# A change to a kernel

A Trainium2 kernel in Tile for eight cores. Each change is traced through the code before it is run; then its result is given, and at the end why.

## The inputs

From the reference program:

~~~python
D_MODEL = 2048
BATCH = 1
SEQ = 256
DEPTH = 1
GRID_W = 64
CTX_LEN = 256
SSM_HEADS = 32
SSM_HEAD_DIM = 64
D_SSM = SSM_HEADS * SSM_HEAD_DIM
SSM_GROUPS = 8
D_STATE = 128
CONV_W = 5
CHUNK = 128
D_CONV_CH = D_SSM + 2 * SSM_GROUPS * D_STATE
ATTN_HEADS = 16
KV_HEADS = 4
HEAD_DIM = 128
D_ATTN = ATTN_HEADS * HEAD_DIM
D_KV = KV_HEADS * HEAD_DIM
ROPE_THETA = 10000.0
Q_BLOCK = 128
D_FF = -(-(8 * D_MODEL) // (3 * 256)) * 256
N_MOD = 6
EPS = 1e-6
PROJ_SIZES = (D_SSM, D_CONV_CH, 2 * SSM_HEADS, D_ATTN, D_KV, D_KV, 2 * D_MODEL)
D_IN = sum(PROJ_SIZES)
kernel_name = 'hybrid_ssd_gqa_prefix_dit_block'
_drawn_inputs = setup_float32
def setup_float32(seed: int = 0) -> dict:
    key = jax.random.key(0)
    ks = jax.random.split(key, 24)
    f32 = jnp.float32
    def nrm(k, shape, fan_in, gain=1.0):
        return jax.random.normal(k, shape, f32) * (gain * fan_in ** -0.5)
    dt0 = jnp.exp(jax.random.uniform(ks[9], (DEPTH, 2, SSM_HEADS), f32,
                                     minval=float(np.log(1e-3)), maxval=float(np.log(1e-1))))
    dt_bias = dt0 + jnp.log(-jnp.expm1(-dt0))
    a_log = jnp.log(jax.random.uniform(ks[10], (DEPTH, 2, SSM_HEADS), f32, minval=1.0, maxval=16.0))
    return {
        'x': jax.random.normal(ks[0], (BATCH, SEQ, D_MODEL), f32),
        'c': jax.random.normal(ks[1], (BATCH, D_MODEL), f32),
        'ctx': jax.random.normal(ks[2], (BATCH, CTX_LEN, D_MODEL), f32),
        'c_ctx': jax.random.normal(ks[3], (D_MODEL,), f32),
        'w_mod': nrm(ks[4], (DEPTH, D_MODEL, N_MOD * D_MODEL), D_MODEL, 0.5),
        'b_mod': 0.02 * jax.random.normal(ks[5], (DEPTH, N_MOD * D_MODEL), f32),
        'norm1': 1.0 + 0.05 * jax.random.normal(ks[6], (DEPTH, D_MODEL), f32),
        'w_in': nrm(ks[7], (DEPTH, D_MODEL, D_IN), D_MODEL),
        'conv_w': nrm(ks[8], (DEPTH, CONV_W, D_CONV_CH), CONV_W),
        'conv_b': 0.02 * jax.random.normal(ks[11], (DEPTH, D_CONV_CH), f32),
        'dt_bias': dt_bias,
        'a_log': a_log,
        'd_skip': 1.0 + 0.1 * jax.random.normal(ks[12], (DEPTH, SSM_HEADS), f32),
        'ssm_norm': 1.0 + 0.05 * jax.random.normal(ks[13], (DEPTH, D_SSM), f32),
        'q_norm': 1.0 + 0.05 * jax.random.normal(ks[14], (DEPTH, HEAD_DIM), f32),
        'k_norm': 1.0 + 0.05 * jax.random.normal(ks[15], (DEPTH, HEAD_DIM), f32),
        'w_ssm_br': nrm(ks[16], (DEPTH, D_SSM, D_MODEL), D_SSM),
        'w_attn_br': nrm(ks[17], (DEPTH, D_ATTN, D_MODEL), D_ATTN),
        'w_o': nrm(ks[18], (DEPTH, D_MODEL, D_MODEL), D_MODEL),
        'norm2': 1.0 + 0.05 * jax.random.normal(ks[19], (DEPTH, D_MODEL), f32),
        'w_ffn_in': nrm(ks[20], (DEPTH, D_MODEL, 2 * D_FF), D_MODEL),
        'w_ffn_out': nrm(ks[21], (DEPTH, D_FF, D_MODEL), D_FF),
    }
def setup_float32(seed=0):
    import zlib
    import numpy as np
    out = dict(_drawn_inputs(seed))
    spreads = {}
    factors = {'ctx': 3.717,
     'norm1': 4.533,
     'conv_b': 8.0,
     'd_skip': 8.0,
     'ssm_norm': 6.292,
     'q_norm': 8.0,
     'k_norm': 8.0,
     'norm2': 3.816}
    for name, (base, spread) in spreads.items():
        noise = np.random.default_rng([zlib.crc32(name.encode()), seed]).standard_normal(out[name].shape)
        drawn = base * np.exp(spread * noise) if base else spread * noise
        out[name] = __import__('jax').numpy.asarray(drawn.astype(out[name].dtype))
    for name, factor in factors.items():
        out[name] = (out[name] * factor).astype(out[name].dtype)
    return out
def setup_inputs():
    return {k: jnp.asarray(v).astype(jnp.bfloat16) for k, v in setup_float32(0).items()}
~~~

## The kernel

This version passes the check below. Parts that the changes do not touch are left out, as marked.

~~~python
import contextlib
import ml_dtypes
import numpy as np
import concourse.bass as bass
from concourse import mybir
F32 = mybir.dt.float32
BF = mybir.dt.bfloat16
F16 = mybir.dt.float16
I32 = mybir.dt.int32
AF = mybir.ActivationFunctionType
ALU = mybir.AluOpType
C8 = ("core_a", "core_b", "hbm")
GROUPS = [list(range(8))]
EPS = 1e-6
KB = 1024
# ... lines 16 to 40 left out
def kernel(tc, ins, outs):
    nc = tc.nc
    out = outs[0]
    V, S, G, T, Q = nc.vector, nc.scalar, nc.gpsimd, nc.tensor, nc.sync
# ... lines 45 to 48 left out
    pidv = nc.vector.partition_id()
# ... lines 50 to 67 left out
    with tc.sbuf_pool(name="w", bufs=1) as wp, tc.sbuf_pool(name="act", bufs=1) as ap, \
            tc.sbuf_pool(name="tmp", bufs=2) as tp, tc.psum_pool(name="pmm", bufs=4) as pm, \
            tc.psum_pool(name="ptr", bufs=2) as pt, tc.psum_pool(name="psm", bufs=2) as ps:
        def mm():
            return pm.tile([128, 512], F32, tag="mm", name="mmt")
        negh = ap.tile([128, 5], F32, name="negh")
        V.memset(negh[:, 0:4], -0.5)
        V.memset(negh[:, 4:5], -1.0)
        def rsq(o, i, n):
            w = o.shape[-1]
            V.tensor_scalar(o, i, n * EPS, None, op0=ALU.add)
            G.tensor_tensor(o, o, negh[:, 0:w], op=ALU.pow)
        def rsqv(o, i, n, sc):
            nt = tp.tile([128, 4], F32, tag="nt", name="nt")
            x, y, t = nt[:, 0:1], nt[:, 1:2], nt[:, 2:3]
            V.tensor_scalar(x, i, n * EPS, None, op0=ALU.add)
            V.tensor_scalar(y.bitcast(I32), x.bitcast(I32), 1, None, op0=ALU.logical_shift_right)
            V.tensor_scalar(y.bitcast(I32), y.bitcast(I32), -1.0, float(0x5F3759DF), op0=ALU.mult, op1=ALU.add)
            V.tensor_scalar(x, x, -0.5, None, op0=ALU.mult)
            for it_ in range(3):
                V.scalar_tensor_tensor(t, y, x, y, op0=ALU.mult, op1=ALU.mult)
                V.scalar_tensor_tensor(y if it_ < 2 else o, t, 1.5, y, op0=ALU.add, op1=ALU.mult)
            if sc != 1.0:
                V.tensor_scalar(o, o, sc, None, op0=ALU.mult)
        def sig2(o, num, th):
            V.scalar_tensor_tensor(o, th, 1.0, num, op0=ALU.add, op1=ALU.mult)
        def sm():
            return ps.tile([128, 512], F32, tag="sm", name="smt")
        sent = []
        SYNC = mybir.DependencyInfo(mybir.DependencyClass.Sync, mybir.DependencyReason.DATA)
        ET = mybir.EngineType
        def after(ins_, on):
            tc.add_manual_dep(ins_.ins, on.ins.name, SYNC, reason="pace")
        def ld(dst, src, depth=2, on=None):
            ins_ = Q.dma_start(out=dst, in_=src)
            if depth and len(sent) >= depth:
                after(ins_, sent[-depth])
            if on is not None:
                after(ins_, on)
            sent.append(ins_)
        trib = ap.tile([128, 6, 128], BF, name="trib")
        sva = wp.tile([128, 128], BF, offset=129 * KB + 512, name="sva")
        svb = wp.tile([128, 128], BF, offset=129 * KB + 768, name="svb")
        svc = wp.tile([64, 128], BF, offset=130 * KB, name="svc")
        svd = wp.tile([4, 128], BF, offset=136 * KB + 256, name="svd")
        svn = wp.tile([14, 128], BF, offset=136 * KB, name="svn")
        xc = ap.tile([128, 4, 256], BF, name="xc")
        S.dma_start(out=xc[:, 2:4, :], in_=ins["x"][0, :, :].rearrange("(t p) n -> p t n", p=128))
        S.dma_start(out=sva[0:16, :], in_=ins["c"][0, :].rearrange("(k p) -> k p", p=128))
        S.dma_start(out=sva[16:32, :], in_=ins["c_ctx"][:].rearrange("(k p) -> k p", p=128))
        S.dma_start(out=xc[:, 0:2, :], in_=ins["ctx"][0, :, :].rearrange("(t p) n -> p t n", p=128))
        S.dma_start(out=trib[:, 5, :], in_=tri_d[:, 1, :])
        S.dma_start(out=svn[0:2, :], in_=ins["norm1"][0, :].rearrange("(j p) -> j p", p=128))
        rope = ap.tile([128, 2, 128], F32, name="rope")
        dtb = ap.tile([128, 8], BF, name="dtb")
        alg = ap.tile([128, 8], BF, name="alg")
        dsk = ap.tile([128, 4], BF, name="dsk")
        qkn = ap.tile([128, 2, 128], BF, name="qkn")
        wm1 = wp.tile([128, 16, 2, 256], BF, offset=76 * KB, name="wm1")
        wmod = ins["w_mod"][0, :, :].rearrange("(k p) (i n) -> p k i n", p=128, i=6)
        win = ins["w_in"][0, :, :].rearrange("(k p) n -> p k n", p=128)
        def load_cols(dst, c0, pidexpr, n, nsplit=1, on=None, depth=4):
            st = 16 // nsplit
            for kk in range(nsplit):
# ... lines 132 to 138 stand in the diff
        with tc.manual_schedule(engines={ET.SP}):
            for kh in range(4):
                if kh == 2:
                    for j in range(2):
                        Q.dma_start(out=svn[2 + 6 * j:8 + 6 * j, :], in_=bmr[:, bass.ds(pid * 256 + 128 * j, 128)])
                for i in range(2):
                    ld(wm1[:, kh * 4:kh * 4 + 4, i, :], wmod[:, kh * 4:kh * 4 + 4, i, bass.ds(pid * 256, 256)], depth=4)
            load_cols(wx[:, :, 0:256], 2048, pid * 256, 256, 2, depth=4)
            Q.dma_start(out=svb[:], in_=ins["conv_w"][0, 0:4, :].rearrange("w (k p) -> (w k) p", p=128))
            Q.dma_start(out=svc[0:32, :], in_=ins["conv_w"][0, 4, :].rearrange("(k p) -> k p", p=128))
            Q.dma_start(out=svc[32:64, :], in_=ins["conv_b"][0, :].rearrange("(k p) -> k p", p=128))
        idb = trib[:, 5, :]
        tri = ap.tile([128, 4, 128], F32, name="tri")
        idf = tri[:, 3, :]
        onesf = tri[:, 2, :]
        oneb = ap.tile([128, 128], BF, name="oneb")
        anegt = ap.tile([128, 8], F32, name="anegt")
        qks = ap.tile([128, 2, 128], F32, name="qks")
        ssq = ap.tile([128, 4], F32, name="ssq")
        ssg = ap.tile([128, 8, 4], F32, name="ssg")
        rx = ap.tile([128, 4], F32, name="rx")
        rdh = wp.tile([128, 4, 2, 128], BF, offset=125 * KB + 512, name="rdh")
        junk = wp.tile([128, 256], F32, offset=124 * KB + 512, name="junk")
        svx = wp.tile([128, 130], F32, offset=130 * KB + 256, name="svx")
        svy = ap.tile([128, 196], F32, name="svy")
        ssmn = ap.tile([128, 2], F32, name="ssmn")
        cvw = ap.tile([128, 6, 4], F32, name="cvw")
        bmodt = ap.tile([128, 6, 2], F32, name="bmodt")
        bmod = bmodt[:].rearrange("p i j -> p (i j)")
        norm2 = svy[:, 192:194]
        cs = ap.tile([128, 16, 4], BF, name="cs")
        cf = ap.tile([128, 16, 2], F32, name="cf")
        ce = ap.tile([128, 2, 32], F32, name="ce")
        mb = ap.tile([128, 2, 2, 2], F32, name="mb")
        hS = wp.tile([128, 2, 2, 256], BF, offset=127 * KB + 512, name="hS")
        hTj = [wp.tile([128, 8, 256], BF, offset=(108 + 4 * j) * KB + 128, name=f"hTx{j}") for j in range(2)]
        hTc = wp.tile([128, 8, 512], BF, offset=116 * KB + 128, name="hTc")
        xT = ap.tile([128, 2, 2, 128], BF, name="xT")
        manual = contextlib.ExitStack()
        manual.enter_context(tc.manual_schedule(engines={ET.DVE, ET.PE, ET.Activation, ET.SP}))
        if True:
            for i in (2, 3, 0, 1):
                V.scalar_tensor_tensor(junk[:], xc[:, i, :], 1.0, xc[:, i, :], op0=ALU.mult, op1=ALU.mult, accum_out=ssq[:, i:i + 1])
            ccf = Gathers([ssg[:], hTj[0][:], hTj[1][:], hTc[:]])
            ccf.allgather(ssg[:], ssq[:])
            svp = pt.tile([128, 1024], BF, tag="tr", name="svp")
            T.transpose(svp[:, 0:32], sva[0:32, :], idb[0:32, 0:32])
            V.tensor_copy(svx[:, 0:32], svp[:, 0:32])
            S.activation(ce[:, 0, :], svx[:, 0:32], AF.Tanh, scale=0.5)
            V.tensor_scalar(ce[:, 1, :], svx[:, 0:32], 0.5, None, op0=ALU.mult)
            sig2(cf[:].rearrange("p k t -> p t k"), ce[:, 1, :].rearrange("p (t k) -> p t k", t=2), ce[:, 0, :].rearrange("p (t k) -> p t k", t=2))
            V.tensor_copy(cs[:, :, 0:2], cf[:])
            V.tensor_tensor(cs[:, :, 2:4], cf[:], cs[:, :, 0:2], op=ALU.subtract)
            norm1 = svx[:, 32:34]
            V.reduce_sum(rx[:], ssg[:].rearrange("p r f -> p f r"), axis=mybir.AxisListType.X)
            V.tensor_scalar(rx[:], rx[:], 1.0 / 2048, EPS, op0=ALU.mult, op1=ALU.add)
            G.tensor_tensor(rx[:], rx[:], negh[:, 0:4], op=ALU.pow)
            mp1 = sm()
            trj = [mm(), mm()]
            def mod1(kh):
                for i in range(2):
# ... lines 200 to 222 left out
            warm = sm()
            for n in range(22):
                T.matmul(warm[:, 0:128], idb, idb, start=True, stop=True)
            V.tensor_copy(svx[:, 32:46], svp[:, 32:46])
            V.tensor_copy(bmodt[:], svx[:, 34:46].rearrange("p (j i) -> p i j", j=2))
            V.tensor_reduce(mb[:].rearrange("p i j t -> p (i j) t"), mp1[:, 0:64].rearrange("p (h g v t) -> p g t h v", h=4, g=4, v=2), op=ALU.add, axis=mybir.AxisListType.XY)
            V.tensor_tensor(mb[:], mb[:], bmod[:, 0:4].rearrange("p (i j) -> p i j", i=2).unsqueeze(3).to_broadcast([128, 2, 2, 2]), op=ALU.add)
            for j in range(2):
                V.tensor_scalar(mb[:, 1, j, :], mb[:, 1, j, :], 1.0, norm1[:, j:j + 1], op0=ALU.add, op1=ALU.mult)
            for n in range(2):
                lo = 256 - 256 * n
                S.activation(hS[:, n, 0, :], trj[0][:, lo:lo + 256], AF.Identity, scale=mb[:, 1, 0, n:n + 1], bias=mb[:, 0, 0, n:n + 1])
                hdone = V.tensor_scalar(hS[:, n, 1, :], trj[1][:, lo:lo + 256], mb[:, 1, 1, n:n + 1], mb[:, 0, 1, n:n + 1], op0=ALU.mult, op1=ALU.add)
                if n == 0:
                    for j in range(2):
                        ccf.send(hTj[j][:], hS[:, 0, j, :])
                else:
                    ccf.send(hTc[:], hS[:, 1, :, :].rearrange("p j t -> p (j t)"))
            ccf.wait()
            ccf.close()
            S.copy(xT[:].rearrange("p a b c -> p (a b c)"), xTp[:, 0:512])
            svq = pt.tile([128, 1024], BF, tag="tr", name="svq")
            T.transpose(svq[:, 0:128], svb[:], idb)
            T.transpose(svq[:, 128:192], svc[:], idb[0:64, 0:64])
            V.tensor_copy(svy[:, 0:192], svq[:, 0:192])
            cvs = svy[:, 0:192].rearrange("p (w k) -> p w k", k=32)
            V.tensor_scalar(cvw[:, :, 0:2], cvs[:, :, bass.ds(pidv * 2, 2)], 0.5, None, op0=ALU.mult)
            V.tensor_scalar(cvw[:, :, 2:4], cvs[:, :, 16:32].rearrange("p w (g k) -> p w g k", g=2)[:, :, :, bass.ds(pidv, 1)].rearrange("p w g k -> p w (g k)"), 0.5, None, op0=ALU.mult)
        def hk(k, lo, n):
            if lo < 256:
                return hTc[:, k // 2, (k % 2) * 256 + lo:(k % 2) * 256 + lo + n]
            return hTj[k % 2][:, k // 2, lo - 256:lo - 256 + n]
        load_cols(wx[:, :, 256:384], 4096, pid * 128, 128, on=hdone)
        load_cols(wx[:, :, 384:512], 5120, pid * 128, 128)
        Q.dma_start(out=trib[:, 0, :], in_=tri_d[:, 0, :])
        Q.dma_start(out=dtb[:], in_=ins["dt_bias"][0, :, :].flatten().partition_broadcast(128))
        Q.dma_start(out=alg[:], in_=ins["a_log"][0, :, :].flatten().partition_broadcast(128))
        ld(wdt[:], win[:, :, 6144:6208], depth=2)
        load_cols(wz[:, :, :], 0, pid * 256, 256, 2)
        load_cols(wqkv[:, :, 256:384], 8256, pid * 512 - (pid // 2) * 896, 128)
        ld(rope[:], rope_d[:], depth=4)
        Q.dma_start(out=qkn[:, 0, :], in_=ins["q_norm"][0, :].partition_broadcast(128))
        Q.dma_start(out=qkn[:, 1, :], in_=ins["k_norm"][0, :].partition_broadcast(128))
        wg = wp.tile([128, 16, 512], BF, offset=76 * KB, name="wg")
        load_cols(wg[:, :, 0:256], 9280, pid * 256, 256, 2)
        Q.dma_start(out=dsk[:], in_=ins["d_skip"][0, :].partition_broadcast(128))
        Q.dma_start(out=svd[0:2, :], in_=ins["norm2"][0, :].rearrange("(j p) -> j p", p=128))
        Q.dma_start(out=svd[2:4, :], in_=ins["ssm_norm"][0, :].rearrange("(j p) -> j p", p=128))
        load_cols(wqkv[:, :, 0:256], 6208, pid * 256, 256, 2)
        load_cols(wg[:, :, 256:512], 11328, pid * 256, 256, 2)
        wsab = wp.tile([128, 2, 16, 256], BF, offset=92 * KB + 128, name="wsab")
        wsb, wab = wsab[:, 0, :, :], wsab[:, 1, :, :]
        def ld_br(parts, on=None):
            for pt_ in parts:
                nm, w, kh = ("w_ssm_br", "w_attn_br")[pt_ // 2], (wsb, wab)[pt_ // 2], pt_ % 2
                ld(w[:, kh * 8:kh * 8 + 8, :], ins[nm][0, kh * 1024:kh * 1024 + 1024, :].rearrange("(k p) n -> p k n", p=128), depth=4, on=on)
        def ld_mod2():
            for i in range(4):
                for kh in range(2):
                    ld(wm2[i][:, kh * 8:kh * 8 + 8, :], wmod[:, kh * 8:kh * 8 + 8, 2 + i, bass.ds(pid * 256, 256)], depth=4)
        G.memset(trib[:, 4, :], 1.0)
        G.tensor_tensor(trib[:, 2, :], trib[:, 4, :], trib[:, 0, :], op=ALU.subtract)
# ... lines 285 to 291 stand in the diff
        avh = ap.tile([128, 2, 4, 8], BF, name="avh")
        dec = ap.tile([128, 80], F32, name="dec")
        dtw = ap.tile([128, 4, 8], F32, name="dtw")
        xtk = ap.tile([128, 4, 256], BF, name="xtk")
        btk = ap.tile([128, 4, 128], BF, name="btk")
        xk = ap.tile([128, 2, 256], BF, name="xk")
        zs = ap.tile([128, 2, 256], BF, name="zs")
        hst = ap.tile([128, 4, 256], BF, name="hst")
        M = ap.tile([128, 4, 512], BF, tag="Mx", bufs=1, name="M")
        vt = ap.tile([128, 4, 128], BF, name="vt")
        qT = ap.tile([128, 2, 4, 128], BF, name="qT")
        kT = ap.tile([128, 2, 512], BF, name="kT")
        yT = ap.tile([128, 2, 2, 128], BF, name="yT")
        oT = ap.tile([128, 512], BF, name="oT")
        mx = ap.tile([128, 4], F32, name="mx")
        sme = ap.tile([128, 4], F32, name="sme")
        sg = ap.tile([128, 4, 256], F32, name="sg")
        m2 = ap.tile([128, 4, 2], F32, name="m2")
        gt1h = ap.tile([128, 2], F32, name="gt1h")
        a2 = ap.tile([128, 2], F32, name="a2")
        gdg = tp.tile([128, 2, 128], F32, tag="t1k", bufs=3, name="gdg")
        ysa = ap.tile([128, 4], F32, name="ysa")
        xas = [ap.tile([128, 2, 129], BF, name=f"xa{i}") for i in range(2)]
        ssG = [ap.tile([8, 128], F32, name=f"ssG{i}") for i in range(2)]
        t = {}
        def hb4(a):
            return a.unsqueeze(2).to_broadcast([128, 4, 64])
        def x4(a):
            return a.rearrange("p (h q) -> p h q", h=4)
        def xs_mm(ch, t0, ks=range(16)):
            if (ch, t0) not in t:
                t[ch, t0] = mm()
            for k in ks:
                T.matmul(t[ch, t0][:, 0:256], wx[:, k, ch * 128:(ch + 1) * 128], hk(k, t0, 256), start=(k == 0), stop=(k == 15))
        def conv(ch, t0):
            def cw(w):
                return cvw[:, w, ch:ch + 1]
            u = t[ch, t0][:, 0:256]
            acc = tp.tile([128, 256], F32, tag="cv", bufs=4, name="acc")
            us = wp.tile([128, 256], F32, offset=(129 + (ch * 2 + t0 // 256) % 3) * KB + 512, name=f"us{ch}{t0}")
            S.activation(acc[:], u, AF.Identity, scale=cw(2), bias=cvw[:, 5, ch:ch + 1])
            S.copy(us[:], u)
            for w in (0, 1, 3, 4):
                d = w - 2
                o0, o1 = max(0, -d), 256 - max(0, d)
                V.scalar_tensor_tensor(acc[:, o0:o1], us[:, o0 + d:o1 + d], cw(w), acc[:, o0:o1], op0=ALU.mult, op1=ALU.add)
            t["conv"] = (ch, t0, acc)
        def conv2(c):
            ch, t0, acc = c
# ... lines 341 to 353 stand in the diff
            S.activation(dta[:], dta[:], AF.Ln, bias=1.0)
        def softplus2():
            V.scalar_tensor_tensor(dt[:], dt[:], 0.0, dta[:], op0=ALU.max, op1=ALU.add)
            V.tensor_tensor(av[:], dt[:], anegt[:].unsqueeze(1).to_broadcast([128, 4, 8]), op=ALU.mult)
            V.tensor_copy(avh[:, 0, :, :], av[:])
            V.tensor_tensor(avh[:, 1, :, :], av[:], avh[:, 0, :, :], op=ALU.subtract)
        def decay_mm():
            dcp = t["dc"] = sm()
            def cols(o, n):
                return dcp[:, o:o + n * 8].rearrange("p (i c) -> p i c", c=8)
            for o, m, ts, cs_ in ((cols(0, 4)[:, :, 0:4], 2, slice(0, 4), slice(0, 4)), (cols(0, 4)[:, :, 4:8], 3, slice(0, 4), slice(4, 8)),
                                  (cols(32, 2)[:, :, 0:4], 0, slice(2, 4), slice(0, 4)), (cols(32, 2)[:, :, 4:8], 1, slice(2, 4), slice(4, 8)),
                                  (cols(48, 4), 4, slice(0, 4), slice(0, 8))):
                for v in range(2):
                    T.matmul(o, trib[:, m, :], avh[:, v, ts, cs_], start=(v == 0), stop=(v == 1))
        def decay_post():
            S.activation(dec[:], t["dc"][:, 0:80], AF.Exp)
            V.tensor_tensor(dtw[:], dec[:, 0:32].rearrange("p (i c) -> p i c", i=4), dt[:], op=ALU.mult)
            V.tensor_tensor(dtw[:, 0, 0:4], dtw[:, 0, 0:4], dec[:, 56:60], op=ALU.mult)
            V.tensor_tensor(dtw[:, 1, 4:8], dtw[:, 1, 4:8], dec[:, 52:56], op=ALU.mult)
        def xb_tr():
            xtp = pt.tile([128, 1024], BF, tag="tr", name="xtp")
            for i in (2, 3, 0, 1):
                for j in range(2):
                    T.transpose(xtp[:, (i * 2 + j) * 128:(i * 2 + j + 1) * 128], fm[:, j, i * 128:(i + 1) * 128], idb)
            V.tensor_copy(xtk[:].rearrange("p a b -> p (a b)"), xtp[:])
            btp = pt.tile([128, 1024], BF, tag="tr", name="btp")
            for i in range(4):
                T.transpose(btp[:, i * 128:(i + 1) * 128], fm[:, 2, i * 128:(i + 1) * 128], idb)
            S.copy(btk[:].rearrange("p a b -> p (a b)"), btp[:, 0:512])
        def xw_pool(part):
            if part == 0:
                t["xw"] = wp.tile([128, 6, 256], BF, offset=132 * KB + 512, name="xw")
            xw = t["xw"]
            for n in range(part * 3, part * 3 + 3):
                i, d = ((0, 0), (1, 0), (0, 1), (1, 1), (2, 0), (3, 1))[n]
                (V if part else G).tensor_tensor(x4(xw[:, n, :]), x4(xtk[:, i, :]), hb4(dtw[:, i, d * 4:d * 4 + 4]), op=ALU.mult)
        def xk_pool(its):
            for it in its:
                G.tensor_tensor(x4(xk[:, it, :]), x4(xtk[:, 2 + it, :]), hb4(dsk[:]), op=ALU.mult)
        def xd_dve():
            xd = t["xd"] = wp.tile([128, 4, 256], BF, offset=136 * KB + 512, name="xd")
            for it in range(2):
                for d in range(2):
                    V.tensor_tensor(x4(xd[:, it * 2 + d, :]), x4(xtk[:, 2 + it, :]), hb4(dt[:, 2 + it, d * 4:d * 4 + 4]), op=ALU.mult)
        def g_mm():
            gp = t["gp"] = sm()
            Gm = t["Gm"] = wp.tile([128, 4, 128], BF, offset=138 * KB + 512, name="Gm")
            for it in range(2):
                T.matmul(gp[:, it * 128:(it + 1) * 128], fm[:, 2, 256 + it * 128:384 + it * 128], fm[:, 3, 256 + it * 128:384 + it * 128], start=True, stop=True)
        def g_post():
            gp, Gm = t["gp"], t["Gm"]
            for it in range(2):
                for d in range(2):
                    V.tensor_tensor(Gm[:, it * 2 + d, :], gp[:, it * 128:(it + 1) * 128], tri[:, d, :], op=ALU.mult)
        def seg_rh(n):
            it, d = n // 2, n % 2
            for v in range(2):
                rh = t["rh", n, v] = tp.tile([128, 4, 128], BF, tag=f"rh{v}", bufs=2, name="rh")
                if n == 2 and v == 0:
                    for h in range(4):
                        S.activation(rh[:, h, :], trib[:, d, :], AF.Copy, scale=av[:, 2 + it, d * 4 + h:d * 4 + h + 1])
                    continue
                (G if v and n != 3 else V).tensor_tensor(rh[:], trib[:, d, :].unsqueeze(1).to_broadcast([128, 4, 128]),
                                              avh[:, v, 2 + it, d * 4:d * 4 + 4].unsqueeze(2).to_broadcast([128, 4, 128]), op=ALU.mult)
        def seg(n):
            ep = mm()
            for v in range(2):
                T.matmul(ep[:], trib[:, 2 + n % 2, :], t["rh", n, v][:].rearrange("p a b -> p (a b)"), start=(v == 0), stop=(v == 1))
            E = t["E", n] = tp.tile([128, 512], BF, tag="E", name="E")
            S.activation(E[:], ep[:], AF.Exp)
        def seg2(n):
            V.tensor_tensor(M[:, n, :].rearrange("p (h t) -> p h t", h=4), t["E", n][:].rearrange("p (h t) -> p h t", h=4),
                            t["Gm"][:, n, :].unsqueeze(1).to_broadcast([128, 4, 128]), op=ALU.mult)
        def z_mm():
            t["z"] = mm()
            for it in range(2):
                for k in range(16):
                    T.matmul(t["z"][:, it * 256:(it + 1) * 256], hk(k, 256 + it * 128, 128), wz[:, k, :], start=(k == 0), stop=(k == 15))
        def z_post():
            ze = tp.tile([128, 512], F32, tag="t2k", bufs=2, name="ze")
            S.activation(ze[:], t["z"][:], AF.Tanh, scale=0.5)
# ... lines 436 to 460 stand in the diff
            cck.allgather(kvG[:], kvs[:])
            cck.close()
            ld_br((1, 2, 3), ks_)
            ld_mod2()
        rtab = wp.tile([128, 2, 2, 3, 128], F32, offset=8 * KB, name="rtab")
        kl = wp.tile([128, 512], F16, offset=14 * KB, name="kl")
        def rope_tab():
            V.tensor_copy(qks[:, 0, :], qkn[:, 0, :])
            V.tensor_scalar(qks[:, 1, :], qkn[:, 1, :], 128 ** 0.5, None, op0=ALU.mult)
            def af(a, f):
                return a.rearrange("p (a f c) -> p a f c", a=2, f=2)[:, :, f, :]
            for it in range(2):
                cs64 = rope[:, it, :].rearrange("p (v a c) -> p v a c", v=2, a=2)
                for h, wv in ((0, qks[:, 0, :]), (2, qks[:, 1, :])):
                    for f in range(2):
                        V.tensor_tensor(af(rtab[:, 0, it, h, :], f), cs64[:, 0], af(wv, f), op=ALU.mult)
                        V.scalar_tensor_tensor(af(rtab[:, 1, it, h, :], f), cs64[:, 1], 1.0 if f else -1.0, af(wv, 1 - f), op0=ALU.mult, op1=ALU.mult)
            S.copy(rtab[:, :, :, 1, :], rtab[:, :, :, 0, :])
        def k_copy():
            V.tensor_copy(kl[:].unsqueeze(1), t["kvG"][:, bass.ds((pidv // 2) * 2, 1), :])
        def v_copy():
            V.tensor_copy(vt[:].rearrange("p i d -> p (i d)").unsqueeze(1), t["kvG"][:, bass.ds((pidv // 2) * 2 + 1, 1), :].bitcast(BF))
        def q_mm(i, ks=range(16)):
            if ("pq", i) not in t:
                t["pq", i] = mm()
            pq = t["pq", i]
            for k in ks:
                T.matmul(pq[:, 0:256], hk(k, i * 128, 128), wqkv[:, k, 0:256], start=(k == 0), stop=(k == 15))
        def q_sq(i):
            pq = t["pq", i]
            sq3 = tp.tile([128, 2], F32, tag="sq3", name="sq3")
            rq = t["rq", i] = tp.tile([128, 2], F32, tag="rq", name="rq")
            jk = wp.tile([128, 128], BF, offset=127 * KB + 512, name=f"jk{i}")
            for h in range(2):
                S.activation(jk[:], pq[:, h * 128:(h + 1) * 128], AF.Square, accum_out=sq3[:, h:h + 1])
            G.tensor_scalar(rq[:], sq3[:], 128 * EPS, None, op0=ALU.add)
            G.tensor_tensor(rq[:], rq[:], negh[:, 0:2], op=ALU.pow)
        def kc_post(i):
            kf = t["kf", i] = tp.tile([128, 128], F32, tag="ssr", name="kf")
            V.tensor_tensor(kf[:], kl[:, i * 128:(i + 1) * 128], qks[:, 1, :], op=ALU.mult)
            S.copy(kcb[:, 0, i, :], kf[:])
        def kc_post_b(i):
            G.tensor_tensor(kcb[:, 1, i, :], t["kf", i][:], kcb[:, 0, i, :], op=ALU.subtract)
        def q_scale(i):
            tq = t["tq", i] = tp.tile([128, 3, 128], F32, tag="t15", bufs=3, name="tq")
            S.copy(tq[:, 2, :], kl[:, i * 128:(i + 1) * 128])
            for h in range(2):
                S.activation(tq[:, h, :], t["pq", i][:, h * 128:(h + 1) * 128], AF.Copy, scale=t["rq", i][:, h:h + 1])
        def qk_post_a(i):
            tq, it = t["tq", i], i - 2
            t1 = t["t1", i] = wp.tile([128, 3, 128], F32, offset=(129 + i - 2) * KB + 512 * (i - 1), name=f"t1{i}")
            t2 = t["t2", i] = tp.tile([128, 3, 128], F32, tag="t15", bufs=3, name="t2")
            V.tensor_tensor(t1[:], tq[:], rtab[:, 0, it, :, :], op=ALU.mult)
            def half(a, x):
                return a.rearrange("p h (a f c) -> p h a f c", a=2, f=2)[:, :, :, x, :]
            for hf in range(2):
                for a in range(2):
                    G.tensor_tensor(half(t2[:], hf)[:, :, a, :], half(tq[:], 1 - hf)[:, :, a, :], half(rtab[:, 1, it, :, :], hf)[:, :, a, :], op=ALU.mult)
        def qk_post_b(i):
            t1, t2, it = t["t1", i], t["t2", i], i - 2
            V.tensor_tensor(t1[:], t1[:], t2[:], op=ALU.add)
            S.copy(qkb[:, 0, it, :, :], t1[:])
# ... lines 523 to 525 left out
        def qk_tr(v):
# ... lines 527 to 535 left out
            (S.copy if v == 0 else V.tensor_copy)(kT[:, v, :], qkp[:, 0:512])
            (S.copy if v == 0 else V.tensor_copy)(qT[:, v, :, :].rearrange("p a b -> p (a b)"), qkp[:, 512:1024])
        def state_mm():
            xw = t["xw"]
            h0p = t["h0"] = mm()
# ... lines 541 to 543 left out
            sxp = t["sx"] = mm()
            T.matmul(sxp[:, 0:256], btk[:, 2, :], xw[:, 4, :], start=True, stop=True)
            T.matmul(sxp[:, 256:512], btk[:, 3, :], xw[:, 5, :], start=True, stop=True)
        def state_post():
# ... lines 548 to 551 left out
            S.copy(hst[:, 0:2, :].rearrange("p a b -> p (a b)"), h0p[:])
        def state_post2():
            htm, sxp = t["htm"], t["sx"]
            V.tensor_tensor(hst[:, 2, :], htm[:, 0, :], sxp[:, 256:512], op=ALU.add)
            V.tensor_tensor(hst[:, 3, :], htm[:, 1, :], sxp[:, 0:256], op=ALU.add)
        def y_mm(it):
            xd = t["xd"]
            yp = t["yp", it] = mm()
# ... lines 560 to 564 left out
            yo = t["yo", it] = mm()
# ... lines 566 to 573 left out
        def y_post_b(it):
            ya, yp = t["ya", it], t["yp", it]
            V.tensor_tensor(ya[:, 0, :], ya[:, 0, :], ya[:, 1, :], op=ALU.add)
            V.tensor_tensor(ya[:, 0, :], ya[:, 0, :], yp[:, 0:256], op=ALU.add)
            (V if it else G).tensor_tensor(ya[:, 0, :], ya[:, 0, :], zs[:, it, :], op=ALU.mult)
        def y_sq(it):
            ya = t["ya", it]
            S.activation(ya[:, 1, :], ya[:, 0, :], AF.Square, accum_out=ysa[:, it:it + 1])
# ... lines 582 to 609 left out
        def score(g):
# ... lines 611 to 613 left out
            sp = mm()
# ... lines 615 to 617 left out
            S.activation(P[:, g, :], sp[:], AF.Exp, bias=mx[:, g:g + 1], accum_out=sme[:, g:g + 1])
# ... lines 619 to 626 left out
        def pt_mm(g):
            P, PT, dg = t["PP"][:, 0:4, :], t["PP"][:, 4:8, :], t["dg"]
            pp = mm()
            for kt in range(4):
                T.matmul(pp[:, kt * 128:(kt + 1) * 128], P[:, g, kt * 128:(kt + 1) * 128], dg[:, g, :], start=True, stop=True)
            (S.copy if g % 2 else V.tensor_copy)(PT[:, :, g * 128:(g + 1) * 128], pp[:].rearrange("p (k q) -> p k q", k=4))
        def pv():
            PT = t["PP"][:, 4:8, :]
            ao = mm()
            for kt in range(4):
                T.matmul(ao[:], vt[:, kt, :], PT[:, kt, :], start=(kt == 0), stop=(kt == 3))
            t["oTc"] = S.copy(oT[:], ao[:])
            t["cc"].allgather(t["oG"][:], oT[:])
        def keep_warm(n):
            w_ = sm()
            for _ in range(n):
                T.matmul(w_[:, 0:128], idb, idb, start=True, stop=True)
        def gate(n, ks=range(16)):
            if ("gq", n) not in t:
                t["gq", n] = mm() if n < 2 else sm()
            gq = t["gq", n]
            for k in ks:
                T.matmul(gq[:, 0:256], wg[:, k, n * 128:(n + 1) * 128], hk(k, 256, 256), start=(k == 0), stop=(k == 15))
        def gate_post(n):
            S.activation(sg[:, n, :], t["gq", n][:, 0:256], AF.Tanh, scale=0.5)
        def mod2_steps():
            t["mp2"] = sm()
            for i in (0, 1, 2, 3):
                for j in range(2):
                    o = i * 2 + j
                    for k in range(16):
                        T.matmul(t["mp2"][:, o * 2:o * 2 + 2], wm2[i][:, k, j * 128:(j + 1) * 128], cs[:, k, 0:4:2], start=(k == 0), stop=(k == 15))
                        yield
        m2s = mod2_steps()
        def mods(n):
            for _ in range(n):
                next(m2s, None)
        def mod2_post():
            mp2 = t["mp2"]
            m2f = m2[:].rearrange("p a b -> p (a b)")
            V.tensor_tensor(m2f, mp2[:, 0:16:2], bmod[:, 4:12], op=ALU.add)
            V.tensor_tensor(m2f, mp2[:, 1:16:2], m2f, op=ALU.add)
            V.tensor_scalar(gt1h[:], m2[:, 0, :], 0.5, None, op0=ALU.mult)
            V.scalar_tensor_tensor(a2[:], m2[:, 2, :], 1.0, norm2, op0=ALU.add, op1=ALU.mult)
            for th in range(2):
                V.tensor_copy(xas[th][:, :, 128:129].rearrange("p j t -> p (j t)"), m2[:, 1, :])
            for j in range(2):
                V.tensor_scalar(gdg[:, j, :], idf, m2[:, 3, j:j + 1], 0.5, op0=ALU.mult, op1=ALU.mult)
        def gt2_bcast():
            gt2b = t["gt2b"] = wp.tile([128, 256], F32, offset=130 * KB + 512, name="gt2b")
            gbp = sm()
            T.matmul(gbp[:, 0:256], onesf, gdg[:].rearrange("p j n -> p (j n)"), start=True, stop=True)
            S.copy(gt2b[:], gbp[:, 0:256])
        wfi = ins["w_ffn_in"][0, :, :].rearrange("(k p) n -> p k n", p=128)
        wfo = ins["w_ffn_out"][0, :, :].rearrange("(r f) n -> r f n", r=8)
        pieces = []
        def open_ffn():
            t["wf"] = wp.tile([128, 16, 1408], BF, offset=0, name="wf")
            t["wo"] = wp.tile([128, 16, 256], BF, offset=76 * KB, name="wo")
            def cut(c0, c1, u, d0, nk):
                for k in range(0, 16, nk):
                    yield t["wf"][:, k:k + nk, d0:d0 + c1 - c0], wfi[:, k:k + nk, bass.ds(pid * 704 + (u * 5632 + c0), c1 - c0)]
            a = [*cut(0, 384, 0, 0, 4), *cut(0, 384, 1, 768, 4)]
            o = [(t["wo"][:, kh * 8:kh * 8 + 8, :], ins["w_o"][0, kh * 1024:kh * 1024 + 1024, :].rearrange("(k p) n -> p k n", p=128)) for kh in range(2)]
            pieces.extend([*a[:3], *o, *a[3:], *cut(384, 704, 0, 384, 4), *cut(384, 640, 1, 1152, 8), *cut(640, 704, 1, 704, 16)])
        def feed(n, on=None, depth=2):
            for _ in range(n):
                ld(*pieces.pop(0), on=on, depth=depth)
        def load_w1():
            for r in range(8):
                ld(w1[:, r, :, :], wfo[r, 0:640, :].rearrange("(i p) n -> p i n", p=128), depth=3)
            for v in range(2):
                ld(w2[v * 64:v * 64 + 64, :, :], wfo[:, 640:704, :].rearrange("(q v) p n -> v p q n", v=2)[v], depth=3)
        if True:
            ld_br((0,))
            ev, od = range(0, 16, 2), range(1, 16, 2)
            xs_mm(0, 256, ev)
            xs_mm(1, 256, ev)
            xs_mm(0, 256, od)
            conv(0, 256)
            xs_mm(1, 256, od)
            segs = [(1, 256), (0, 0), (1, 0), (2, 256), (2, 0), (3, 256)]
            for n, (ch, t0) in enumerate(segs):
                if n:
                    xs_mm(ch, t0)
                c0 = t["conv"]
# ... lines 713 to 732 stand in the diff
            xk_pool((0,))
            gate(1)
            mpool = tc.manual_schedule(engines={ET.Pool})
            mpool.__enter__()
            seg_rh(0)
            seg_rh(1)
            z_post()
            q_mm(2, range(8))
            g_mm()
            decay_mm()
            q_mm(2, range(8, 16))
            decay_post()
            g_post()
            gate_post(0)
            q_sq(2)
            gate_post(1)
            svr = pt.tile([128, 1024], BF, tag="tr", name="svr")
            T.transpose(svr[:, 0:4], svd[:], idb[0:4, 0:4])
            V.tensor_copy(svy[:, 192:196], svr[:, 0:4])
            V.tensor_scalar(ssmn[:], svy[:, 194:196], 16.0, None, op0=ALU.mult)
            seg(0)
            seg(1)
            q_mm(3)
            seg_rh(2)
            xw_pool(0)
            k_copy()
            seg_rh(3)
            xw_pool(1)
            v_copy()
            q_scale(2)
            q_sq(3)
            kc_post(0)
            kc_post(1)
            qk_post_a(2)
            seg2(0)
            seg2(1)
            q_scale(3)
            seg(2)
            seg(3)
            gate(2, range(8))
            state_mm()
            xd_dve()
            state_post()
            gate(2, range(8, 16))
            gate_post(2)
            qk_post_a(3)
            xk_pool((1,))
            state_post2()
            seg2(2)
            seg2(3)
            y_mm(0)
            gate(3, range(8))
            qk_post_b(2)
            qk_post_b(3)
            y_post(0)
            kc_post_b(0)
            kc_post_b(1)
            qk_post_c(2)
            qk_post_c(3)
            y_mm(1)
            gate(3, range(8, 12))
# ... lines 794 to 843 left out
        def branch(th, n):
            w = wsb if n < 2 else wab
            j = n % 2
            if ("bp", th) not in t:
                t["bp", th] = mm()
# ... lines 849 to 853 left out
        def merge(th):
# ... lines 855 to 857 left out
            done = V.tensor_tensor(mb2[:], mt[:, 0:2, :], mt[:, 2:4, :], op=ALU.add)
            t["cc"].allgather(mGa[:, th, :, :], mb2[:].rearrange("p j t -> p (j t)"))
            feed(1, done, 3)
        def wo_mm(th, js=(0, 1)):
            if ("op", th) not in t:
                t["op", th] = mm()
# ... lines 864 to 866 left out
        def mid_post(th):
            xm, xa = xms[th], xas[th]
            sqb = t["sqb", th] = tp.tile([128, 2, 128], BF, tag="t5", bufs=4, name="sqb")
            for j in range(2):
                V.scalar_tensor_tensor(xm[:, j, :], t["op", th][:, j * 128:(j + 1) * 128], gt1h[:, j:j + 1], xT[:, j, th, :], op0=ALU.mult, op1=ALU.add)
# ... lines 872 to 875 left out
            S.activation(sqb[:], xm, AF.Square)
        def sums(th):
            sqb = t["sqb", th]
            sp2 = sm()
# ... lines 880 to 888 left out
        def xm_tr(th):
            xkp = sm()
            for j in range(2):
                T.transpose(xkp[:, j * 128:(j + 1) * 128], xms[th][:, j, :], idf)
            S.copy(xmk[th][:], xkp[:, 0:256])
        def norm(th):
            rp = sm()
# ... lines 896 to 904 left out
        def norm2b(th):
            rp = sm()
            T.matmul(rp[:, 0:128], onesf, t["rdg", th][:], start=True, stop=True)
            V.tensor_copy(rbs[th][:], rp[:, 0:128])
        def ffn_mm(th, i, us=(0, 1)):
            if ("fp", th, i) not in t:
                t["fp", th, i] = mm()
# ... lines 912 to 917 left out
        def post_a(th, i):
# ... lines 919 to 923 left out
            V.tensor_tensor(tgu[:, 0:n, :], fv[:, 0:n, 0:128], rb[:].unsqueeze(1).to_broadcast([128, n, 128]), op=ALU.mult)
# ... lines 925 to 932 left out
        def post_b(th, i):
            hid, bs, tgu, sl = hids[th], t["bs", th, i], t["tgu", th, i], t["sl", th, i]
            pe = 128 if i < 5 else 64
            V.scalar_tensor_tensor(tgu[0:pe, 0, :], tgu[0:pe, 0, :], bs[0:pe, 0:1], tgu[0:pe, 1, :], op0=ALU.add, op1=ALU.mult)
# ... lines 937 to 944 left out
        def out_g1(th, lo, hi, rs):
            if ("fo", th, lo) not in t:
                t["fo", th, lo] = mm()
# ... lines 948 to 950 left out
        def out_g2(th, lo, hi, fG):
# ... lines 952 to 957 left out
            V.tensor_tensor(fb[:, lo:hi], ft[:, lo:hi], xmk[th][:, lo:hi], op=ALU.add)
# ... lines 959 to 1040 left out
~~~

## The check

Each version is built for the chip and then run in the instruction-level simulator with its race detector on. The run must end, and the outputs must be finite and agree with the reference within bounds. A version can fail by a data race, a semaphore race, a deadlock, NaN or inf, wrong values, a read of memory that it has not written, or a refusal by the build. The simulator fills memory that was never written with NaN and refuses most reads of bytes that still belong to an earlier tile. Tile gives a tile its slot at its first write; tiles of one tag take their slots in the order in which the code first writes them, while other ready work may be reordered; a deadlock over slots is found when the kernel is built.

## Change 1, to the kernel above

~~~diff
--- before.py
+++ after.py
@@ -132,7 +132,7 @@
                 ld(dst[:, kk * st:(kk + 1) * st, :], win[:, kk * st:(kk + 1) * st, bass.ds(pidexpr + c0, n)], on=on, depth=depth)
         wx = wp.tile([128, 16, 512], BF, offset=0, name="wx")
         wdt = wp.tile([128, 16, 64], BF, offset=16 * KB, name="wdt")
-        wqkv = wp.tile([128, 16, 384], BF, offset=18 * KB, name="wqkv")
+        wqkv = wp.tile([128, 16, 392], BF, offset=18 * KB, name="wqkv")
         wz = wp.tile([128, 16, 256], BF, offset=34 * KB, name="wz")
         wm2 = [wp.tile([128, 16, 256], BF, offset=(44 + 8 * i) * KB, name=f"wm2{i}") for i in range(4)]
         bmr = ins["b_mod"][0, :].rearrange("(i n) -> i n", i=6)
@@ -285,7 +285,6 @@
         G.tensor_tensor(trib[:, 1, :], trib[:, 2, :], idb, op=ALU.add)
         G.tensor_tensor(trib[:, 3, :], trib[:, 0, :], idb, op=ALU.subtract)
         fm = ap.tile([128, 4, 512], BF, name="fm")
-        wds = ap.tile([128, 16, 2, 4], BF, name="wds")
         dt = ap.tile([128, 4, 8], F32, name="dt")
         dta = ap.tile([128, 4, 8], F32, name="dta")
         av = ap.tile([128, 4, 8], F32, name="av")
@@ -341,13 +340,9 @@
             ex = tp.tile([128, 256], F32, tag="cv", bufs=4, name="ex")
             S.activation(ex[:], acc[:], AF.Tanh)
             sig2(fm[:, ch, t0:t0 + 256], acc[:], ex[:])
-        def dt_mm():
-            t["dt"] = sm()
-            for i in range(4):
-                for k in range(16):
-                    T.matmul(t["dt"][:, i * 8:i * 8 + 8], hk(k, i * 128, 128), wds[:, k, :, :].rearrange("p d h -> p (d h)"), start=(k == 0), stop=(k == 15))
         def softplus():
-            V.tensor_tensor(dt[:], t["dt"][:, 0:32].rearrange("p (i c) -> p i c", i=4), dtb[:].unsqueeze(1).to_broadcast([128, 4, 8]), op=ALU.add)
+            for g_ in (1, 0):
+                V.tensor_tensor(dt[:, 2 * g_:2 * g_ + 2, :], kvt(g_)[:, :, 128:136], dtb[:].unsqueeze(1).to_broadcast([128, 2, 8]), op=ALU.add)
             V.tensor_scalar(dta[:], dt[:], -1.0, None, op0=ALU.mult)
             V.tensor_tensor(dta[:], dta[:], dt[:], op=ALU.min)
             S.activation(dta[:], dta[:], AF.Exp)
@@ -436,25 +431,29 @@
             sig2(zs[:].rearrange("p a b -> p (a b)"), t["z"][:], ze[:])
         qkb = wp.tile([128, 2, 2, 3, 128], BF, offset=124 * KB + 512, name="qkb")
         kcb = wp.tile([128, 2, 2, 128], BF, offset=128 * KB + 512, name="kcb")
-        kvc = wp.tile([128, 2, 512], F16, offset=30 * KB, name="kvc")
-        kvs = wp.tile([128, 512], F16, offset=32 * KB, name="kvs")
+        kvc = wp.tile([128, 2, 512], F16, offset=31 * KB, name="kvc")
+        kvs = wp.tile([128, 512], F16, offset=33 * KB, name="kvs")
+        def kvt(g_):
+            return t["kv", g_][:, 0:272].rearrange("p (i d) -> p i d", i=2)
         def kv_mm():
-            t["kv"] = mm()
-            for i in (2, 3, 0, 1):
-                for k in range(16):
-                    T.matmul(t["kv"][:, i * 128:(i + 1) * 128], hk(k, i * 128, 128), wqkv[:, k, 256:384], start=(k == 0), stop=(k == 15))
+            for g_ in (1, 0):
+                t["kv", g_] = mm()
+                for i in range(2):
+                    for k in range(16):
+                        T.matmul(kvt(g_)[:, i, :], hk(k, (2 * g_ + i) * 128, 128), wqkv[:, k, 256:392], start=(k == 0), stop=(k == 15))
         def kv_sq():
-            kv = t["kv"]
             rk = t["rk"] = tp.tile([128, 8], F32, tag="rk", bufs=1, name="rk")
             jk = wp.tile([128, 128], BF, offset=127 * KB + 512, name="jkv")
-            for i in range(4):
-                S.activation(jk[:], kv[:, i * 128:(i + 1) * 128], AF.Square, accum_out=rk[:, i:i + 1])
-            S.copy(kvc[:, 1, :].bitcast(BF), kv[:])
+            for i in (2, 3, 0, 1):
+                S.activation(jk[:], kvt(i // 2)[:, i % 2, 0:128], AF.Square, accum_out=rk[:, i:i + 1])
+            for g_ in (1, 0):
+                S.copy(kvc[:, 1, g_ * 256:(g_ + 1) * 256].bitcast(BF).rearrange("p (i d) -> p i d", i=2), kvt(g_)[:, :, 0:128])
             G.tensor_scalar(rk[:, 4:8], rk[:, 0:4], 128 * EPS, None, op0=ALU.add)
             G.tensor_tensor(rk[:, 4:8], rk[:, 4:8], negh[:, 0:4], op=ALU.pow)
         def kv_send():
-            V.tensor_tensor(kvc[:, 0, :].rearrange("p (i d) -> p i d", i=4), t["kv"][:].rearrange("p (i d) -> p i d", i=4),
-                            t["rk"][:, 4:8].unsqueeze(2).to_broadcast([128, 4, 128]), op=ALU.mult)
+            for g_ in (1, 0):
+                V.tensor_tensor(kvc[:, 0, g_ * 256:(g_ + 1) * 256].rearrange("p (i d) -> p i d", i=2), kvt(g_)[:, :, 0:128],
+                                t["rk"][:, 4 + 2 * g_:6 + 2 * g_].unsqueeze(2).to_broadcast([128, 2, 128]), op=ALU.mult)
             ks_ = V.tensor_copy(kvs[:].unsqueeze(1), kvc[:, bass.ds(pidv % 2, 1), :])
             kvG = t["kvG"] = wp.tile([128, 8, 512], F16, offset=0, name="kvG")
             cck = Gathers([kvG[:]])
@@ -713,20 +712,19 @@
                 conv(ch, t0)
                 conv2(c0)
                 if n == 2:
-                    V.tensor_copy(wds[:], wdt[:].rearrange("p k (d h) -> p k d h", d=2)[:, :, :, bass.ds(pidv * 4, 4)])
+                    V.tensor_copy(wqkv[:, :, 384:392].rearrange("p k (d h) -> p k d h", d=2), wdt[:].rearrange("p k (d h) -> p k d h", d=2)[:, :, :, bass.ds(pidv * 4, 4)])
             z_mm()
             conv2(t["conv"])
-            dt_mm()
             V.memset(oneb[:], 1.0)
             for n in (0, 4):
                 V.tensor_copy(tri[:, n // 2:n // 2 + 2, :], trib[:, n:n + 2, :])
             S.activation(anegt[:], alg[:], AF.Exp)
             V.tensor_scalar(anegt[:], anegt[:], -1.0, None, op0=ALU.mult)
-            softplus()
             kv_mm()
             gate(0)
             rope_tab()
             kv_sq()
+            softplus()
             kv_send()
             xb_tr()
             softplus2()
~~~

### Trace

1. Hunks in order.
 - `wqkv` grows from 384 to 392 columns at 18 KB.
 - `wds` is dropped from `ap`.
 - `dt_mm` and its `sm()` bank go, and `softplus` reads `kvt(g_)[:, :, 128:136]`.
 - `kvc` and `kvs` move up 1 KB, and `kvt` is new.
 - `kv_mm` takes two `mm()` banks, and `kv_sq` and `kv_send` loop over them.
 - At n == 2 the DVE copy lands in `wqkv[:, :, 384:392]`. `softplus()` now follows `kv_sq()`.

2. SBUF bytes, which sit close. `wqkv` is 16 x 392 x 2 = 12544 bytes from 18432, ending at 30976. `kvc` starts at 31744 and holds 2 x 512 x 2 = 2048, ending at 33792. `kvs` starts there with 1024 bytes, ending at 34816, exactly where `wz` (34 KB) begins. `wdt` is 16384 to 18432, below `wqkv`. `rtab` ends at 14 KB, `kl` at 15 KB, and `kvG` fills 0 to 8 KB. None of the printed tiles live at that time overlap. Had `kvc` stayed at 30720 it would have cut into `wqkv`'s last 256 bytes, which `q_mm` still needs afterwards; the new offset avoids that. `wf` later spans 0 to 44 KB and covers both the old and the new places. Whether a tile in the left-out lines uses 33 to 34 KB is not visible. `ap` shrinks by 256 bytes.

3. Who writes `wqkv[:, :, 384:392]`? `V.tensor_copy(wqkv[:, :, 384:392].rearrange("p k (d h) -> p k d h", d=2), ...)` runs at n == 2, before `kv_mm()`. The output is 16 rows of 8 contiguous elements with step 392; the source keeps its three free dims and its dynamic offset `pidv * 4`. It is SBUF to SBUF on DVE, one input, and so legal. Columns 256:384 come from `load_cols(wqkv[:, :, 256:384], 8256, ...)`. The moving operand `wqkv[:, k, 256:392]` thus has two writers, both traced ahead of the matmul, so Tile has a dependency on each.

4. Could the copy and the load of `wqkv[:, :, 0:256]` conflict? Their bytes are disjoint: row k spans 784k to 784k+512 for the load and 784k+768 to 784k+784 for the copy. If the tracker were coarse, the copy would wait for that load. The SP queue before that load holds `wm1`, `wx`, `wdt`, `wz`, `wqkv[:, :, 256:384]`, `rope`, `wg` and small vectors. `wg` overlaps `wm1`, whose readers are the earlier modulation matmuls. `ld` paces on earlier sends and on `hdone`, an earlier DVE instruction. None of them needs DVE past n == 2, so even the coarse reading gives delay and no cycle.

5. PSUM shape. `t["kv", g_][:, 0:272]` with i=2 gives d=136. First trip g_=1, i=0, k=0: out columns 0..135, `hk(0, 256, 128)`, start set. Middle trip g_=1, i=1: columns 136..271, `hk(k, 384, 128)`. Last trip g_=0, i=1, k=15: `hk(15, 128, 128)` reads `hTc[:, 7, 384:512]`, inside 512. Each moving operand is 136 columns, and 272 fp32 is 1088 bytes, within one 2 KiB bank.

6. Does the second `start=(k == 0)` spoil the first group? The Trainium skill's PSUM page says that such a matmul clears the bits of the whole bank over its quadrants and leaves the data. Group i=0 has issued k=15 before i=1 begins, and PE matmuls complete in program order by that page. No later matmul adds to columns 0..135, so the finished sums stay. The two g_ values use separate banks.

7. Slots of tag `mm`, four buffers. The sequence around the change is conv tiles, z, kv1, kv0, gq0, gq1, pq2, ep0. The conv tiles are read only by `S.activation(acc[:], u, ...)` and `S.copy(us[:], u)`, both traced before `z_mm`, so z, kv1, kv0 and gq0 obtain slots. gq1 is the fifth and now needs a release before its PE instructions can go. With slots from any free tile, kv1 or kv0 is free after `kv_send`. With strict rotation gq1 waits for z, whose last read, `z_post()`, stands later in the code than `gate(1)`. Is that a cycle?

8. Following the stricter case: `z_post` is one ACT Tanh and one DVE op. DVE before it holds `softplus`, `kv_send`, the `xtk` copy, `softplus2` and part of `seg_rh(0)` and `seg_rh(1)`. Their sources are the kv banks, `xtp` transposes (PE before `gate(1)`), `avh` and `trib`. ACT before it holds `kv_sq`, Exp, Ln and the `btk` copy. Pool computes the `rk` power and the low-half `rh` products from `avh`. Nothing in those chains reads gq1 or any PE work after it. So both policies make progress; PE merely stalls. pq2 then has a slot, since `gate_post(0)` and `gate_post(1)` are ACT reads and kv and z are gone by then. ep0 and ep1 come after those reads, as do pq3 and the rest.

9. Tag `sm`, two buffers, loses one entry. Order becomes mp1, warm, gp, dc, then later ones. mp1 is read by the DVE reduce before, warm has no reader, so gp and dc get both slots, and `decay_post` and `g_post` free them before `gate(2)`'s `sm()`. No stall that cannot clear.

10. `softplus` on DVE. dt rows 2g:2g+2 receive tokens blocks 2g and 2g+1, matching `kv_mm`'s `(2 * g_ + i) * 128`; the eight columns are (d h), as `dtb` and the old `wds` had them. One PSUM input, one SBUF input: within the skill's limit of one PSUM tensor input per DVE instruction. `dtb` broadcasts to [128, 2, 8]. Rows 2:4 and 0:2 together fill `dt` before `dta` reads it. `kvt` is defined later in the text than `softplus` but before the call, so the name resolves.

11. `kv_sq`: i=2 reads `kvt(1)[:, 0, 0:128]` into `rk[:, 2:3]`; i=1 reads `kvt(0)[:, 1, 0:128]` into `rk[:, 1:2]`. All four columns are written before Pool adds EPS. Pool touches only SBUF. The ACT copy writes `kvc[:, 1, 256:512]` then `[0:256]`, a same-size bitcast into SBUF, so PSUM's narrow-write warning does not apply.

12. `kv_send`: g=1 uses `rk[:, 6:8]`, g=0 uses `rk[:, 4:6]`, each over 2 x 128. Both halves of `kvc[:, 0, :]` are written before `ks_` selects with `pidv % 2`. ACT and DVE both read each kv bank; Tile serialises same-bank pairs of two engines, so neither collides.

13. Removed names: printed lines no longer use `wds`, `t["dt"]` or `t["kv"]`. `softplus2` still follows `softplus`; ACT runs `kv_sq` then Exp and Ln, and `dta` goes through the same chain. Moving `rope_tab` ahead on DVE only needs `rope`, `qkn` and the end of `wx`'s readers, all traced earlier.

14. Weighing: indices, operand rules, bytes and slots all close. The riskiest new access is the read of `wqkv[:, k, 256:392]`, whose last eight columns are closed by the DVE copy at n == 2; next is the second `mm()` bank, closed by `kv_send`'s and `z_post`'s reads not depending on `gate(1)`. What remains is hidden tiles around 30 to 34 KB. The forecast is that the version will pass.

Verdict before the run: it passes the check (chance of passing: 86 in 100).

### Result

The version passed the check.

## Why change 1 passed

A near version deadlocked:

~~~text
concourse.bass_interp.DeadlockException: Deadlock detected!
Tile kvc_411 (needed by I-759, InstTensorCopy from kernel.py::450) is waiting for a slot of tag 'offset=30720 bytes=2048 bufs=1 align_bytes=32' of pool 'w' (bufs=1); live tiles on the bytes of that tag's free slots: wqkv_140.
Tile mmt_809 (needed by I-810, InstMatmult from kernel.py::648) is waiting for a slot of tag 'mm' of pool 'pmm' (bufs=4); all of that tag's slots are held by mmt_610, mmt_651, mmt_684, mmt_717.
If the tiles on a line above must be live at the same time, raise bufs= for their tag or give some of them another tag.
[cut]
~~~

From that version to this one:

~~~diff
--- before.py
+++ after.py
@@ -432,6 +432,6 @@
         qkb = wp.tile([128, 2, 2, 3, 128], BF, offset=124 * KB + 512, name="qkb")
         kcb = wp.tile([128, 2, 2, 128], BF, offset=128 * KB + 512, name="kcb")
-        kvc = wp.tile([128, 2, 512], F16, offset=30 * KB, name="kvc")
-        kvs = wp.tile([128, 512], F16, offset=32 * KB, name="kvs")
+        kvc = wp.tile([128, 2, 512], F16, offset=31 * KB, name="kvc")
+        kvs = wp.tile([128, 512], F16, offset=33 * KB, name="kvs")
         def kvt(g_):
             return t["kv", g_][:, 0:272].rearrange("p (i d) -> p i d", i=2)
~~~

The deciding place is the address of `kvc`. `wqkv` is widened to 392 columns, so it starts at 18432 and ends at 18432 + 16 x 392 x 2 = 30976. `kvc = wp.tile([128, 2, 512], F16, offset=31 * KB, name="kvc")` starts at 31744, 768 bytes beyond it. `kvs` then fills 33792 to 34816, ending where `wz` begins.

The near version kept `kvc` at 30720, 256 bytes inside `wqkv`. Its message names `kvc_411` waiting for a slot on whose bytes `wqkv_140` is live, and a matmul waiting for an `mm` slot with all four held. That matmul is likely the one of `gate(1)`, and the four tiles likely z, both kv banks and the first gate tile.

The cycle is then closed. `wqkv` stays live until `q_mm(3)`, which PE reaches only after `gate(1)`. `gate(1)` needs a slot, and the kv banks are freed only by reads that follow or include the writes to `kvc`. `z_post()` stands later too.

The rule comes from the message and the text of the check: a tile gets its slot at its first write, and not while another live tile holds those bytes. With the bytes disjoint, `kv_sq` and `kv_send` proceed and free two banks.

On a chip. No chip run of this version is shown, and a pass in the simulator leaves that open.

The trace in hindsight. Steps 2, 7 and 8 decided it: disjoint bytes, then no wait chain back to `gate(1)`.

Step 2 is false in "cut into `wqkv`'s last 256 bytes, which `q_mm` still needs". `q_mm` reads columns 0:256, and the last row's part of those ends at 30192 + 512 = 30704, below 30720. What it keeps is the whole tile live, and the result of the overlap is a deadlock, not a cut.

Step 8 is right that pq2 has a slot, but false in one reason, "since `gate_post(0)` and `gate_post(1)` are ACT reads". `gate_post(0)` stands on ACT behind `decay_post`, whose matmuls PE reaches only after pq2 has its bank. The slots come from z and the two kv banks, the step's other reason; gq1 takes one, pq2 another.

The pass settles the doubt of step 2 about unseen tiles at 33 to 34 KB, and step 7's question of a cycle.

To carry over. When a tile at a fixed offset grows, recompute its end against every tile placed after it; if they overlap, check whether the older tile's last reader waits, through queue order and PSUM slots, on the newer tile's first write.
